# A change to a kernel

A Trainium2 kernel in Tile for eight cores. Each change is traced through the code before it is run; then its result is given, and at the end why.

## The inputs

From the reference program:

~~~python
D_MODEL = 1024
BATCH = 1
SEQ = 256
DEPTH = 2
ATTN_HEAD_DIM = 64
ATTN_GROUPS = ((128, 1), (512, 4), (2048, 16))
ATTN_HEADS_PER_GROUP = 4
ATTN_HEADS = ATTN_HEADS_PER_GROUP * len(ATTN_GROUPS)
ATTN_WIDTH = ATTN_HEADS * ATTN_HEAD_DIM
ATTN_OUT_WIDTH = ATTN_HEADS_PER_GROUP * ATTN_HEAD_DIM
BAND_BLOCK = 128
CONV_WIDTH = 3 * D_MODEL // 4
CONV_K = 3
HGRN_HEAD_DIM = 128
HGRN_WIDTH = 3 * D_MODEL // 4
HGRN_HEADS = HGRN_WIDTH // HGRN_HEAD_DIM
HGRN_CHUNK = 64
LB_FLOOR = 1e-30
N_BRANCHES = 3
SPLIT_SIZES = (ATTN_WIDTH,) * 3 + (CONV_WIDTH,) * 3 + (HGRN_WIDTH,) * 4 + (D_MODEL,) * N_BRANCHES
IN_COLS = sum(SPLIT_SIZES)
D_FF_DENSE = 2816
N_EXPERTS = 8
TOP_K = 2
D_FF_EXPERT = 3584
N_DENSE = (DEPTH + 1) // 2
N_MOE = DEPTH // 2
RMS_EPS = 1e-6
NEG_BIG = -1e30
kernel_name = "hybrid_dilated_attn_shortconv_hgrn2_moe"
_drawn_inputs = setup_float32
def setup_float32(seed: int = 0) -> dict:
    key = jax.random.key(0)
    ks = jax.random.split(key, 22)
    f32 = jnp.float32
    def nrm(k, shape, fan_in):
        return jax.random.normal(k, shape, f32) * (fan_in ** -0.5)
    def gain(k, shape):
        return 1.0 + 0.1 * jax.random.normal(k, shape, f32)
    return {
        "x": jax.random.normal(ks[0], (BATCH, SEQ, D_MODEL), f32),
        "attn_norm": gain(ks[1], (DEPTH, D_MODEL)),
        "ffn_norm": gain(ks[2], (DEPTH, D_MODEL)),
        "w_in": nrm(ks[3], (DEPTH, D_MODEL, IN_COLS), D_MODEL),
        "q_norm": gain(ks[4], (DEPTH, ATTN_HEAD_DIM)),
        "k_norm": gain(ks[5], (DEPTH, ATTN_HEAD_DIM)),
        "conv_w": nrm(ks[6], (DEPTH, CONV_K, CONV_WIDTH), CONV_K),
        "hgrn_lower_bounds": 0.5 * jax.random.normal(ks[7], (DEPTH, HGRN_WIDTH), f32),
        "hgrn_out_norm": gain(ks[8], (DEPTH, HGRN_HEAD_DIM)),
        "w_proj_a": nrm(ks[9], (DEPTH, ATTN_OUT_WIDTH, D_MODEL), ATTN_OUT_WIDTH),
        "w_proj_b": nrm(ks[10], (DEPTH, CONV_WIDTH, D_MODEL), CONV_WIDTH),
        "w_proj_c": nrm(ks[11], (DEPTH, HGRN_WIDTH, D_MODEL), HGRN_WIDTH),
        "w_out": nrm(ks[12], (DEPTH, D_MODEL, D_MODEL), D_MODEL),
        "dense_w1": nrm(ks[13], (N_DENSE, D_MODEL, D_FF_DENSE), D_MODEL),
        "dense_w3": nrm(ks[14], (N_DENSE, D_MODEL, D_FF_DENSE), D_MODEL),
        "dense_w2": nrm(ks[15], (N_DENSE, D_FF_DENSE, D_MODEL), D_FF_DENSE),
        "router_w": nrm(ks[16], (N_MOE, D_MODEL, N_EXPERTS), D_MODEL),
        "moe_w1": nrm(ks[17], (N_MOE, N_EXPERTS, D_MODEL, D_FF_EXPERT), D_MODEL),
        "moe_w3": nrm(ks[18], (N_MOE, N_EXPERTS, D_MODEL, D_FF_EXPERT), D_MODEL),
        "moe_w2": nrm(ks[19], (N_MOE, N_EXPERTS, D_FF_EXPERT, D_MODEL), D_FF_EXPERT),
    }
def setup_float32(seed=0):
    import zlib
    import numpy as np
    out = dict(_drawn_inputs(seed))
    spreads = {}
    factors = {'k_norm': 2.928, 'hgrn_lower_bounds': 3.389}
    for name, (base, spread) in spreads.items():
        noise = np.random.default_rng([zlib.crc32(name.encode()), seed]).standard_normal(out[name].shape)
        drawn = base * np.exp(spread * noise) if base else spread * noise
        out[name] = __import__('jax').numpy.asarray(drawn.astype(out[name].dtype))
    for name, factor in factors.items():
        out[name] = (out[name] * factor).astype(out[name].dtype)
    return out
def setup_inputs():
    return {k: jnp.asarray(v).astype(jnp.bfloat16) for k, v in setup_float32(0).items()}
~~~

## The kernel

This version passes the check below. Parts that the changes do not touch are left out, as marked.

~~~python
import numpy as np
import ml_dtypes
import concourse.bass as bass
from concourse import mybir
BF = mybir.dt.bfloat16
F32 = mybir.dt.float32
I32 = mybir.dt.int32
F16 = mybir.dt.float16
ALU = mybir.AluOpType
ACT = mybir.ActivationFunctionType
AX = mybir.AxisListType
EPS = 1e-6
LEVELS = (64, 32, 16, 8, 4, 2, 1)
CAP = 96
MOE_BUFS = 7
TURN = 12
LN_SHIFT = float(2.0 ** 40)
BIG = 43.0
LN_OFF = float(40.0 * np.log(2.0))
GROUP = [list(range(8))]
AXES = ("core_a", "core_b", "hbm")
def input_shard_spec():
# ... lines 23 to 34 left out
def _hgrn_constants():
# ... lines 36 to 43 left out
    iota = np.tile(np.arange(3 * CAP), (128, 1))
# ... lines 45 to 48 left out
def _attention_bias():
    t = np.arange(256)[:, None]
    s = np.arange(256)[None, :]
    out = []
    for window, d in ((128, 1), (512, 4), (2048, 16)):
        ok = (s <= t) & ((t - s) % d == 0) & ((t - s) // d <= window // d)
        out.append(np.where(ok, 0.0, -1e30))
    b = np.stack(out, axis=1).astype(np.float32)
    return b.reshape(2, 128, 768)
def kernel(tc, ins, outs):
# ... lines 59 to 61 left out
    c_f16 = nc.inline_tensor(hf_np, name="c_f16")
    c_b16 = nc.inline_tensor(hb_np.astype(bf), name="c_b16")
    c_bias = nc.inline_tensor(_attention_bias().astype(bf), name="c_bias")
    import contextlib
    es = contextlib.ExitStack()
    with es:
        ent = es.enter_context
        cst = ent(tc.sbuf_pool(name="cst", bufs=1))
        wts = ent(tc.sbuf_pool(name="wts", bufs=1))
        moe = ent(tc.sbuf_pool(name="moe", bufs=MOE_BUFS))
        wk = ent(tc.sbuf_pool(name="wk", bufs=1))
# ... lines 73 to 75 left out
        def bank(chain="h", dt=F32):
            pool = {"h": psh, "a": psa, "c": psc}[chain]
            n = 512 if dt == F32 else 1024
            return pool.tile([128, n], dt, name="b" + chain, tag="b" + chain)
        mm = nc.tensor.matmul
        V, S, P = nc.vector, nc.scalar, nc.gpsimd
        def after(inst, earlier):
            tc.add_manual_dep(inst.ins, earlier.ins.name, mybir.DependencyInfo(mybir.DependencyClass.NoSync, mybir.DependencyReason.DATA), reason="order")
            return inst
        xin = wk.tile([128, 2, 1024], BF, name="xin", tag="t0")
        xv = ins["x"][0].rearrange("(a p) f -> p a f", p=128)
        for a in range(2):
            nc.sync.dma_start(out=xin[:, a, :], in_=xv[:, a, :])
        pid = nc.sync.partition_id()
        head = pid % 6
        slot = pid // 2
        qhalf = pid % 2
        vpid = nc.vector.partition_id()
        small = ent(nc.allow_non_contiguous_dma(reason="small parameter vectors"))
        bulk = []
        def load(out, in_):
            d = nc.sync.dma_start(out=out, in_=in_)
            if bulk:
                after(d, bulk[-1])
            if len(bulk) >= 4:
                tc.add_manual_dep(d.ins, bulk[-4].ins.name, mybir.DependencyInfo(mybir.DependencyClass.Sync, mybir.DependencyReason.DATA), reason="pace")
            bulk.append(d)
            return d
        def halves(out, in_):
            n = out.shape[1] // 2
            load(out[:, 0:n], in_[:, 0:n])
            load(out[:, n:], in_[:, n:])
        W = {}
        def load_proj(l):
            w = ins["w_in"][l].rearrange("(k p) f -> p k f", p=128)
            hg = wts.tile([128, 8, 4, 128], BF, name="w_hg", tag="w_hg")
            for j in range(3):
                halves(hg[:, :, j, :], w[:, :, bass.ds(4608 + j * 768 + head * 128, 128)])
            at = wts.tile([128, 8, 3, 3, 64], BF, name="w_at", tag="w_at")
            for j in (1, 2, 0):
                for g in range(3):
                    load(at[:, :, j, g, :], w[:, :, bass.ds(j * 768 + g * 256 + slot * 64, 64)])
            cv = wts.tile([128, 8, 3, 96], BF, name="w_cv", tag="w_cv")
            for j in range(3):
                load(cv[:, :, j, :], w[:, :, bass.ds(2304 + j * 768 + pid * 96, 96)])
            halves(hg[:, :, 3, :], w[:, :, bass.ds(6912 + head * 128, 128)])
            W[l] = (hg, at, cv)
        def load_gates(l):
            w = ins["w_in"][l].rearrange("(k p) f -> p k f", p=128)
            gt = wts.tile([128, 8, 3, 128], BF, name="w_gt", tag="w_gt")
            for j in range(3):
                halves(gt[:, :, j, :], w[:, :, bass.ds(7680 + j * 1024 + pid * 128, 128)])
            W[l] += (gt,)
        def load_merge(l):
            wpa = wts.tile([64, 4, 128], BF, name="wpa", tag="wpa")
            load(wpa[:], ins["w_proj_a"][l].rearrange("(h e) f -> e h f", e=64))
            wpb = wts.tile([96, 8, 128], BF, name="wpb", tag="wpb")
            load(wpb[:], ins["w_proj_b"][l].rearrange("(k p) f -> p k f", p=96))
            wpc = wts.tile([128, 6, 128], BF, name="wpc", tag="wpc")
            load(wpc[:], ins["w_proj_c"][l].rearrange("(k p) f -> p k f", p=128))
            wo = wts.tile([128, 8, 128], BF, name="wo", tag="wo")
            halves(wo[:], ins["w_out"][l].rearrange("(k p) f -> p k f", p=128))
            W[l] += (wpa, wpb, wpc, wo)
        ones = cst.tile([128, 128], BF, name="ones")
        nc.vector.memset(ones[:], 1.0)
        ones4 = cst.tile([128, 512], BF, name="ones4")
        nc.vector.memset(ones4[:], 1.0)
        def warm(n, src=None, chain="c"):
            b = bank(chain)
            src = ones[:] if src is None else src
            for _ in range(n):
                mm(b[:, 0:256], src, ones4[0:src.shape[0], 0:256], start=True, stop=True, skip_group_check=True)
        warm(18)
        hb = cst.tile([128, hb_np.shape[1]], BF, name="hb")
        ident, trib, MASK = hb[:, 0:128], hb[:, 128:256], hb[:, 256:704]
        hf = cst.tile([128, hf_np.shape[1]], F16, name="hf")
        M_KQ, M_GT, M_LE, iota = hf[:, 0:896], hf[:, 896:1024], hf[:, 1024:1152], hf[:, 1152:1152 + 3 * CAP]
        gr = cst.tile([32, 128], BF, name="gr")
# ... lines 154 to 157 left out
        og_b = cst.tile([128, 2], BF, name="og_b")
        qkg = cst.tile([64, 4], BF, name="qkg")
        for l in range(2):
            nc.gpsimd.dma_start(out=qkg[:, l:l + 1], in_=ins["q_norm"][l].rearrange("(p o) -> p o", o=1))
            nc.gpsimd.dma_start(out=qkg[:, 2 + l:3 + l], in_=ins["k_norm"][l].rearrange("(p o) -> p o", o=1))
            nc.gpsimd.dma_start(out=og_b[:, l:l + 1], in_=ins["hgrn_out_norm"][l].rearrange("(p o) -> p o", o=1))
        nc.gpsimd.dma_start(out=hf[:], in_=c_f16[:, :])
        nc.gpsimd.dma_start(out=hb[:, 128:704], in_=c_b16[:, 128:704])
        load_proj(0)
        xsb = wk.tile([128, 2, 128], BF, name="xsb")
        load(xsb[:], xv[:, :, bass.ds(pid * 128, 128)])
        abias = cst.tile([128, 768], BF, name="abias")
        load(abias[:], c_bias[:, :, :].rearrange("h t s -> (h t) s")[bass.ds(qhalf * 128, 128), :])
        cw_b = cst.tile([96, 6], BF, name="cw_b")
        for l in range(2):
            load(cw_b[:, 3 * l:3 * l + 3], ins["conv_w"][l].rearrange("j c -> c j")[bass.ds(pid * 96, 96), :])
        lbb = cst.tile([128, 2, 128], BF, name="lbb")
        for l in range(2):
            load(lbb[:, l, :], ins["hgrn_lower_bounds"][l:l + 1, bass.ds(head * 128, 128)].broadcast_to([128, 128]))
        gf = cst.tile([128, 4, 8], F32, name="gf")
# ... lines 178 to 180 left out
        gown = cst.tile([128, 4], F32, name="gown")
        qks = cst.tile([64, 2], F32, name="qks")
        nc.vector.scalar_tensor_tensor(out=qks[:], in0=qkg[:, 0:2], scalar=0.125, in1=qkg[:, 2:4], op0=ALU.mult, op1=ALU.mult)
        ogn = cst.tile([128, 2], F32, name="ogn")
        V.tensor_scalar(out=ogn[:], in0=og_b[:], scalar1=-1.0, scalar2=None, op0=ALU.mult)
        cw = cst.tile([96, 6], F32, name="cw")
        nc.vector.tensor_copy(cw[:], cw_b[:])
        eps_t = cst.tile([128, 1], F32, name="eps_t")
        nc.vector.memset(eps_t[:], EPS)
        onesf = cst.tile([128, 128], F32, name="onesf")
        P.memset(onesf[:], 1.0)
        identf = cst.tile([128, 128], F32, name="identf")
        P.tensor_copy(identf[:], ident)
        V.tensor_copy(gown[:], gf[:, :, bass.ds(vpid, 1)].rearrange("p l o -> p (l o)"))
        def softplus(out, in_):
            S.activation(out=out, in_=in_, func=ACT.Exp)
            return S.activation(out=out, in_=out, func=ACT.Ln, bias=1.0)
        def sigmoid_neg(out, in_):
            V.tensor_scalar(out=out, in0=in_, scalar1=BIG, scalar2=None, op0=ALU.min)
            softplus(out, out)
            return S.activation(out=out, in_=out, func=ACT.Exp, scale=-1.0)
        def flat(n, name):
            return moe.tile([128, n], BF, name=name, tag=name[:4])
        def load_dense():
            w1 = flat(4096, "mw13_1")[:, 0:2816].rearrange("p (k f) -> p k f", k=8)
            w3 = flat(4096, "mw13_2")[:, 0:2816].rearrange("p (k f) -> p k f", k=8)
            halves(w1, ins["dense_w1"][0].rearrange("(k p) f -> p k f", p=128))
            halves(w3, ins["dense_w3"][0].rearrange("(k p) f -> p k f", p=128))
            w2 = [flat(2048, "mw2x_1").rearrange("p (k f) -> p k f", k=2), flat(2048, "mw2x_2")]
            halves(w2[0], ins["dense_w2"][0][0:256, :].rearrange("(k p) f -> p k f", p=128))
            load(w2[1][0:96, 0:1024], ins["dense_w2"][0][256:352, :])
            W["dense"] = (w1, w3, [w2[0][:, 0, :], w2[0][:, 1, :], w2[1][:, 0:1024]])
        rwo = cst.tile([128, 8], BF, name="rwo")
        zeros = cst.tile([128, 128], BF, name="zeros")
        P.memset(zeros[:], 0.0)
        G = 14
        def load_moe(g, start=None, tiles=None):
            put = start or (lambda out, in_: halves(out, in_))
            w13, w2 = tiles or (flat(4096, "mw13"), flat(2048, "mw2x"))
            w13 = w13[:, 0:4096].rearrange("p (c k f) -> p c k f", c=2, k=8)
            w2 = w2[:, 0:2048].rearrange("p (k f) -> p k f", k=2)
            cs = bass.ds(256 * g, 256)
            put(out=w13[:, 0], in_=ins["moe_w1"][0, 0].rearrange("(k p) f -> p k f", p=128)[:, :, cs])
            put(out=w13[:, 1], in_=ins["moe_w3"][0, 0].rearrange("(k p) f -> p k f", p=128)[:, :, cs])
            put(out=w2, in_=ins["moe_w2"][0, 0][cs, :].rearrange("(k p) f -> p k f", p=128))
            return w13[:, 0], w13[:, 1], w2
        @contextlib.contextmanager
        def exchanges(dsts):
            with tc.collective(replica_groups=GROUP, shared_outs=[d[:] for d in dsts], sems=len(dsts)) as cc:
                sems, incs = list(cc.sems), {}
                def start(i, src, **how):
                    incs[i] = cc.remote_dma_broadcast_einops(dsts[i][:], src, remote_sem=sems[i], **(how or {"repeat": "R p f -> S p R f"}))
                def land(i):
                    cc.wait_inc(sems[i], incs[i], acquire=[dsts[i][:]])
                def send(i, src, **how):
                    start(i, src, **how)
                    land(i)
                yield start, land, send, cc.rebase
        load_merge(0)
        load_gates(0)
        load_dense()
        ss = wk.tile([128, 2], F32, name="ss", tag="ss")
        for a in range(2):
            junk = wk.tile([128, 1024], BF, name="junk", tag="ec")
            S.activation(out=junk[:], in_=xin[:, a, :], func=ACT.Square, accum_out=ss[:, a:a + 1])
        xg = wk.tile([128, 8, 260], BF, name="xg", tag="xg", bufs=2)
        tbs = [bank("h", BF), bank("a", BF)]
        for a in range(2):
            for k in range(8):
                nc.tensor.transpose(tbs[k // 4][:, (k % 4) * 256 + a * 128:(k % 4) * 256 + a * 128 + 128], xin[:, a, k * 128:k * 128 + 128], ident)
        warm(8)
        for k in range(8):
            V.tensor_scalar(out=xg[:, k, 0:256], in0=tbs[k // 4][:, (k % 4) * 256:(k % 4) * 256 + 256], scalar1=gf[:, 0, k:k + 1], scalar2=None, op0=ALU.mult)
        xs = wk.tile([128, 256], F32, name="xs", tag="xs", bufs=2)
        def own_slice():
            b = bank("c", BF)
            for a in range(2):
                nc.tensor.transpose(b[:, a * 128:a * 128 + 128], xsb[:, a, :], ident)
            V.tensor_copy(xs[:], b[:, 0:256])
        def rms(ss):
            r = wk.tile([128, 2], F32, name="rcol", tag="rcol")
            S.activation(out=r[:], in_=ss[:], func=ACT.Ln, scale=1.0 / 1024, bias=eps_t[:])
            S.activation(out=r[:], in_=r[:], func=ACT.Exp, scale=-0.5)
            return r
        def gathered(xg):
            ss = wk.tile([128, 2], F32, name="ss", tag="ss")
            V.tensor_reduce(out=ss[:], in_=xg[:, :, 256:260].rearrange("p r (h a) -> p a r h", a=2), axis=AX.XY, op=ALU.add)
            return rms(ss)
        def spread(rcol, on=None):
            dr = wk.tile([128, 2, 128], F32, name="dr", tag="dr")
            rb = bank("c")
            for a in range(2):
                (on or P).tensor_scalar(out=dr[:, a, :], in0=ident, scalar1=rcol[:, a:a + 1], scalar2=None, op0=ALU.mult)
                mm(rb[:, a * 128:a * 128 + 128], onesf[:], dr[:, a, :], start=True, stop=True, skip_group_check=True)
            rrow = wk.tile([128, 256], F32, name="rrow", tag="rrow")
            S.activation(out=rrow[:], in_=rb[:, 0:256], func=ACT.Copy)
            return rrow[:]
        def mixer(l, xg, xs, rcol, gi):
            hg, at, cv, wpa, wpb, wpc, wo, gt = W[l]
            sig = wk.tile([128, 2, 256], F32, name="sig", tag="sig")
            sf = wk.tile([128, 2, 256], F32, name="sf", tag="sf")
            qs = wk.tile([128, 2, 128], BF, name="qs", tag="qs")
            vv = wk.tile([128, 2, 128], BF, name="vv", tag="vv")
# ... lines 284 to 291 left out
            rneg = wk.tile([128, 2], F32, name="rneg", tag="rneg")
            V.tensor_scalar(out=rneg[:], in0=rcol[:], scalar1=-1.0, scalar2=None, op0=ALU.mult)
            xgo = wk.tile([128, 8, 128], BF, name="xgo", tag="t0")
            V.tensor_copy(xgo[:], xg[:, :, bass.ds(vqh * 128, 128)])
            rkv = wk.tile([128, 3, 1], F32, name="rkv", tag="rkv")
# ... lines 297 to 299 left out
            for a in range(3):
                pb = bank("a")
                for k in range(8):
                    if a < 2:
                        mm(pb[:, 0:384], xg[:, k, a * 128:a * 128 + 128], at[:, k, 1:3, :, :], start=k == 0, stop=k == 7)
                    else:
                        mm(pb[:, 0:192], xgo[:, k, :], at[:, k, 0, :, :], start=k == 0, stop=k == 7)
# ... lines 307 to 315 left out
            lh = wk.tile([128, 2, 128], F16, name="lh", tag="lh")
# ... lines 317 to 323 left out
            kb = wk.tile([128, 2, 128], BF, name="kb", tag="kb")
            V.tensor_scalar(out=kb[:], in0=f, scalar1=-1.0, scalar2=1.0, op0=ALU.mult, op1=ALU.add)
            rrow = spread(rcol)
            def gate(n, lo, lhs):
                pb = bank("c")
                for j in range(n):
                    for k in range(8):
                        mm(pb[:, j * 256:j * 256 + 256], lhs(j)[:, k, :], xg[:, k, 0:256], start=k == 0, stop=k == 7, skip_group_check=True)
                z = sg[:, lo:lo + n, :]
                for j in range(n):
                    zj = z[:, j, :]
                    V.scalar_tensor_tensor(out=zj, in0=pb[:, j * 256:j * 256 + 256], scalar=-1.0, in1=rrow, op0=ALU.mult, op1=ALU.mult)
                    if lo == 0:
                        V.tensor_scalar(out=gm[:], in0=zj, scalar1=BIG, scalar2=None, op0=ALU.min)
                    else:
                        V.tensor_scalar(out=zj, in0=zj, scalar1=BIG, scalar2=None, op0=ALU.min)
                if lo == 0:
                    S.activation(out=z[:, 0, :], in_=gm[:], func=ACT.Exp)
                    S.activation(out=z[:, 0, :], in_=z[:, 0, :], func=ACT.Ln, bias=1.0)
                    S.activation(out=z[:, 0, :], in_=z[:, 0, :], func=ACT.Exp, scale=-1.0)
                    return
                softplus(z, z)
                S.activation(out=z, in_=z, func=ACT.Exp, scale=-1.0)
            gm = wk.tile([128, 256], F32, name="gm", tag="gm")
            sg = wk.tile([128, 4, 256], F32, name="sg", tag="sg")
            gate(1, 0, lambda j: hg[:, :, 3, :])
            V.tensor_tensor(out=gm[:], in0=gm[:], in1=sg[:, 0, :], op=ALU.mult)
            va = wk.tile([128, 2, 3, 64], BF, name="va", tag="va")
            sqa = wk.tile([128, 3, 3, 64], F32, name="sqa", tag="sqa")
            rq = wk.tile([128, 3, 3], F32, name="rq", tag="rq")
# ... lines 354 to 361 left out
            nrm = wk.tile([128, 9, 64], BF, name="nrm", tag="nrm")
            for a, pb in enumerate(apb):
                V.tensor_tensor(out=nrm[:, a * 3:a * 3 + 3, :], in0=pb[:, 0:192].rearrange("p (g e) -> p g e", g=3), in1=rq[:, a, :].unsqueeze(2).broadcast_to([128, 3, 64]), op=ALU.mult)
            kT = wk.tile([64, 3, 2, 128], BF, name="kT", tag="kT")
            qT = wk.tile([64, 3, 128], BF, name="qT", tag="qT")
# ... lines 367 to 377 left out
            mx = wk.tile([128, 2], F32, name="mx", tag="mx")
# ... lines 379 to 387 left out
            nmax = wk.tile([128, 1], F32, name="nmax", tag="nmax")
            V.tensor_scalar(out=nmax[:], in0=mx[:, 0:1], scalar1=mx[:, 1:2], scalar2=-1.0, op0=ALU.max, op1=ALU.mult)
            pr = wk.tile([128, 768], BF, name="pr", tag="pr")
            dd = wk.tile([128, 2], F32, name="dd", tag="dd")
# ... lines 392 to 394 left out
            den = wk.tile([128, 1], F32, name="den", tag="den")
            V.tensor_tensor(out=den[:], in0=dd[:, 0:1], in1=dd[:, 1:2], op=ALU.add)
            V.reciprocal(out=den[:], in_=den[:])
            dg = wk.tile([128, 128], BF, name="dg", tag="dg")
            V.tensor_scalar(out=dg[:], in0=ident, scalar1=den[:], scalar2=None, op0=ALU.mult)
            pT = wk.tile([128, 768], BF, name="pT", tag="pT")
            for lo, hi in ((0, 4), (4, 6)):
                pt = bank("a")
                for j in range(lo, hi):
                    mm(pt[:, (j - lo) * 128:(j - lo) * 128 + 128], pr[:, j * 128:j * 128 + 128], dg[:], start=True, stop=True, skip_group_check=True)
                if lo == 0:
                    V.tensor_copy(pT[:, 0:384], pt[:, 0:384])
                    S.activation(out=pT[:, 384:512], in_=pt[:, 384:512], func=ACT.Copy)
                else:
                    S.activation(out=pT[:, 512:768], in_=pt[:, 0:256], func=ACT.Copy)
            ob = bank("a")
            for j in range(6):
                mm(ob[0:64, 0:128], va[:, j % 2, j // 2, :], pT[:, j * 128:j * 128 + 128], start=j == 0, stop=j == 5)
            ma = wk.tile([64, 128], BF, name="ma", tag="ma")
            V.tensor_copy(ma[:], ob[0:64, 0:128])
            QE = wk.tile([128, 2, 7, 128], BF, name="QE", tag="QE")
            KE = wk.tile([128, 2, 7, 128], BF, name="KE", tag="KE")
            kqT = wk.tile([128, 2, 2, 128], BF, name="kqT", tag="kqT")
            lT = wk.tile([128, 2, 128], BF, name="lT", tag="lT")
            for a in range(2):
                E = wk.tile([128, 8, 128], BF, name="E", tag="E", bufs=2)
# ... lines 421 to 434 left out
            sc = wk.tile([128, 2, 576], BF, name="sc", tag="sc")
            scL = wk.tile([128, 128], BF, name="scL", tag="scL")
# ... lines 437 to 457 left out
            for j, o in ((0, c1[0:96, 0:256]), (2, c1[0:96, 256:512]), (1, c2[0:96, 0:256])):
                for k in range(8):
                    mm(o, cv[:, k, j, :], xg[:, k, 0:256], start=k == 0, stop=k == 7, skip_group_check=True)
            xc = wk.tile([96, 3, 256], F32, name="xc", tag="xc")
            V.tensor_tensor(out=xc[:, 0:2, :], in0=c1[0:96, :].rearrange("p (c t) -> p c t", c=2), in1=rrow[0:96].unsqueeze(1).broadcast_to([96, 2, 256]), op=ALU.mult)
            V.tensor_tensor(out=xc[:, 2, :], in0=c2[0:96, 0:256], in1=rrow[0:96], op=ALU.mult)
            u = wk.tile([96, 2, 256], F32, name="u", tag="u")
            P.tensor_tensor(out=u[:, 0, :], in0=xc[:, 0, :], in1=xc[:, 1, :], op=ALU.mult)
            V.tensor_scalar(out=u[:, 1, :], in0=u[:, 0, :], scalar1=cw[:, 3 * l:3 * l + 1], scalar2=None, op0=ALU.mult)
            for j in (1, 2):
                V.scalar_tensor_tensor(out=u[:, 1, j:], in0=u[:, 0, :256 - j], scalar=cw[:, 3 * l + j:3 * l + j + 1], in1=u[:, 1, j:], op0=ALU.mult, op1=ALU.add)
            mb = wk.tile([96, 256], BF, name="mb", tag="mb")
            V.tensor_tensor(out=mb[:], in0=u[:, 1, :], in1=xc[:, 2, :], op=ALU.mult)
            if l:
                load_more(0)
            sqo = wk.tile([128, 256], BF, name="sqo", tag="sqo")
# ... lines 474 to 476 left out
            rn = wk.tile([128, 256], F32, name="rn", tag="rn")
# ... lines 478 to 480 left out
            mc = wk.tile([128, 256], BF, name="mc", tag="mc")
            V.tensor_tensor(out=mc[:], in0=gm[:], in1=rn[:], op=ALU.mult)
            eb = wk.tile([96, 8, 256], BF, name="eb", tag="eb")
            ec = wk.tile([128, 8, 256], BF, name="ec", tag="ec")
            ea = wk.tile([64, 8, 128], BF, name="ea", tag="ea")
            em = wk.tile([128, 8, 256], BF, name="em", tag="t0")
            xn = wk.tile([128, 8, 292 if l else 260], BF, name="xg", tag="xg", bufs=2)
# ... lines 488 to 493 left out
        def merge(l, xg, xs, gi, rrow, gate, sg, eb, ea, ec, em, xn, send):
# ... lines 495 to 502 left out
            mg = wk.tile([128, 3, 256], F32, name="mg", tag="xc")
            def branch(i, pairs):
                y = bank("ahc"[i])
                for n, (w, e) in enumerate(pairs):
                    mm(y[:, 0:256], w, e, start=n == 0, stop=n == len(pairs) - 1)
                V.tensor_tensor(out=mg[:, i, :], in0=y[:, 0:256], in1=sg[:, 1 + i, :], op=ALU.mult)
# ... lines 509 to 513 left out
            mgb = wk.tile([128, 256], BF, name="mgb", tag="mgb")
# ... lines 515 to 521 left out
        def residual(xs, delta, gi, xg, send, route=False):
            xn = wk.tile([128, 256], F32, name="xs", tag="xs", bufs=2)
            V.tensor_tensor(out=xn[:], in0=delta, in1=xs[:], op=ALU.add)
            warm(5)
            n = 18 if route else 2
            xb = wk.tile([128, 256 + 2 * n], BF, name="xb", tag="xb")
            sq = wk.tile([128, 256], BF, name="sq", tag="sqo")
            S.activation(out=sq[:], in_=xn[:], func=ACT.Square)
            xh = wk.tile([128, 256], BF, name="xh", tag="mgb") if route else xb
            V.tensor_scalar(out=xh[:, 0:256], in0=xn[:], scalar1=gown[:, gi:gi + 1], scalar2=None, op0=ALU.mult)
            st = bank("a")
            if route:
                tb = bank("a", BF)
                for a in range(2):
                    nc.tensor.transpose(tb[:, a * 128:a * 128 + 128], xh[:, a * 128:a * 128 + 128], ident)
                S.activation(out=xb[:, 0:256], in_=tb[:, 0:256], func=ACT.Copy)
            for a in range(2):
                cols = slice(a * 128, a * 128 + 128)
                mm(st[:, a:a + 1], sq[:, cols], ones[:, 0:1], start=True, stop=True, skip_group_check=True)
                if route:
                    mm(st[:, 2 + 8 * a:10 + 8 * a], xh[:, cols], rwo[:], start=True, stop=True, skip_group_check=True)
            V.tensor_copy(xb[:, 256:256 + n], st[:, 0:n])
            V.tensor_tensor(out=xb[:, 256 + n:], in0=st[:, 0:n], in1=xb[:, 256:256 + n], op=ALU.subtract)
            send(xb[:])
            warm(16, xb[:, 132:260])
            return (xg, xn) if route else (xg, xn, gathered(xg))
        def dense(xg, xs, rcol, gi):
            ey = wk.tile([128, 8, 256], BF, name="ey", tag="ec")
            xn = wk.tile([128, 8, 260], BF, name="xg", tag="xg", bufs=2)
            with exchanges([ey, xn]) as (start, land, send, _):
                return dense_body(xg, xs, rcol, gi, ey, xn, send)
        def dense_body(xg, xs, rcol, gi, ey, xn, send):
            w1, w3, w2 = W["dense"]
            rrow = spread(rcol, V)
            act = wk.tile([128, 3, 256], BF, name="act", tag="pr")
            for j in range(3):
# ... lines 558 to 562 left out
                h = wk.tile([128, 2, 256], F32, name="h13", tag="E", bufs=2)
# ... lines 564 to 566 left out
            my = wk.tile([128, 8, 256], BF, name="my", tag="sg")
# ... lines 568 to 583 left out
            for r in range(8):
                mm(xd[:, 0:256], ident, ey[:, r, :], start=r == 0, stop=r == 7)
            return residual(xs, xd[:, 0:256], gi, xn, lambda xb: send(1, xb))
        vqh = vpid % 2
        state = mixer(0, xg, xs, rms(ss), 2)
        state = dense(*state, 1)
        load_proj(1)
        load(rwo[:], ins["router_w"][0][bass.ds(pid * 128, 128), :])
        mw = [load_moe(g) for g in range(3)]
# ... lines 593 to 595 left out
        def load_more(part):
            def over(tag, n):
                return wts.tile([128, n], BF, name=tag + "_m", tag=tag)
            if part == 0:
                mw.append(load_moe(MOE_BUFS, tiles=(over("w_hg", 4096), over("w_cv", 2304))))
                return
            mw.append(load_moe(MOE_BUFS + 1, tiles=(over("w_at", 4608), over("w_gt", 3072))))
            mw.extend(load_moe(g) for g in range(MOE_BUFS + 2, G))
        lbv = cst.tile([128, 128], F32, name="lbv")
        oml = cst.tile([128, 128], F32, name="oml")
        V.tensor_tensor(out=lbv[:], in0=lbb[:, 0, :], in1=lbb[:, 1, :], op=ALU.subtract)
        sigmoid_neg(lbv[:], lbv[:])
        V.tensor_scalar(out=oml[:], in0=lbv[:], scalar1=-1.0, scalar2=1.0, op0=ALU.mult, op1=ALU.add)
        V.tensor_scalar(out=lbv[:], in0=lbv[:], scalar1=1e-30, scalar2=None, op0=ALU.max)
        xg, xs = mixer(1, *state, 3)
        def cleared(chain, stop=False):
            y = [bank(chain), bank(chain)]
            for b in y:
                mm(b[:, :], zeros[:], ones4[:], start=True, stop=stop, skip_group_check=True)
            return y
        yt = cleared("c")
        warm(12, chain="a")
        ls = wk.tile([128, 18], F32, name="ls")
        V.tensor_reduce(out=ls[:], in_=xg[:, :, 256:292].rearrange("p r (h c) -> p c r h", h=2), axis=AX.XY, op=ALU.add)
        lo = ls[:, 2:18].rearrange("p (a e) -> p a e", a=2)
        rcol = rms(ls[:, 0:2])
        top = wk.tile([128, 2, 8], F32, name="top")
        for a in range(2):
            V.max(out=top[:, a, :], in_=lo[:, a, :])
        selb = wk.tile([128, 2, 8], BF, name="selb")
        V.tensor_tensor(out=selb[:], in0=lo, in1=top[:, :, 1:2].broadcast_to([128, 2, 8]), op=ALU.is_ge)
        pb = bank("h")
# ... lines 628 to 632 left out
        own = wk.tile([128, 2, 2, 1], F32, name="own")
        V.tensor_tensor(out=own[:, 1], in0=selb[:, :, bass.ds(vpid, 1)], in1=rcol[:].unsqueeze(2), op=ALU.mult)
        pos = wk.tile([128, 3, 8], F32, name="pos")
        V.tensor_copy(pos[:].rearrange("p a e -> p (a e)"), pb[:, 0:24])
        V.tensor_copy(own[:, 0], pos[:, 0:2, bass.ds(vpid, 1)])
        def dispatch(places):
            pm = wk.tile([128, 2, CAP], BF, name="pm", tag="pm")
            for a in range(2):
                V.tensor_scalar(out=pm[:, a, :], in0=places, scalar1=own[:, 0, a, :], scalar2=own[:, 1, a, :], op0=ALU.is_equal, op1=ALU.mult)
            hgT = wk.tile([128, 8, CAP], BF, name="hgT", tag="pT")
            for c in range(2):
                b = bank("h")
                for d in range(4):
                    for a in range(2):
                        dd = c * 4 + d
                        mm(b[:, d * CAP:d * CAP + CAP], xg[:, dd, a * 128:a * 128 + 128], pm[:, a, :], start=a == 0, stop=a == 1, skip_group_check=True)
                dst = hgT[:, c * 4:c * 4 + 4, :].rearrange("p d t -> p (d t)")
                if c:
                    S.activation(out=dst, in_=b[:, 0:4 * CAP], func=ACT.Copy)
                else:
                    V.tensor_copy(dst, b[:, 0:4 * CAP])
            return hgT
        def hidden(hgT, w1, w3):
            hb = bank("h")
            for c, w in ((0, w1), (1, w3)):
                for j in range(2):
                    o = hb[:, (2 * c + j) * CAP:(2 * c + j) * CAP + CAP]
                    for k in range(8):
                        mm(o, w[:, k, j * 128:j * 128 + 128], hgT[:, k, :], start=k == 0, stop=k == 7, skip_group_check=True)
            si = wk.tile([128, 2 * CAP], F32, name="si", tag="si", bufs=2)
            S.activation(out=si[:], in_=hb[:, 0:2 * CAP], func=ACT.Silu)
            act = wk.tile([128, 2, CAP], BF, name="ea_act", tag="ea_act", bufs=3)
            V.tensor_tensor(out=act[:].rearrange("p j t -> p (j t)"), in0=hb[:, 2 * CAP:4 * CAP], in1=si[:], op=ALU.mult)
            return act
        def second(yo, act, w2, last=False):
            for j in range(2):
                for c in range(2):
                    mm(yo[c][0:CAP, :], act[:, j, :], w2[:, j, c * 512:c * 512 + 512], start=False, stop=last and j == 1, skip_group_check=True)
        def second_t(yt, act, w2, last=False):
            for j in range(2):
                for d in range(8):
                    mm(yt[d // 4][:, d % 4 * CAP:d % 4 * CAP + CAP], w2[:, j, d * 128:d * 128 + 128], act[:, j, :], start=False, stop=last and j == 1 and d % 4 == 3, skip_group_check=True)
        def slots_out(yo):
            yb = wk.tile([CAP, 1024], BF, name="yb", tag="u")
            V.tensor_copy(yb[:, 0:512], yo[0][0:CAP, :])
            S.activation(out=yb[:, 512:1024], in_=yo[1][0:CAP, :], func=ACT.Copy)
            return yb
        def first_pass(between):
            acts = []
            for g in range(G):
                acts.append(hidden(hgT, mw[g][0], mw[g][1]))
                if g == TURN + 1:
                    yo = cleared("a")
                    for c in range(2):
                        for d in range(4):
                            mm(yo[c][0:CAP, d * 128:d * 128 + 128], ytb[:, c * 4 + d, :], ident, start=False, stop=False, skip_group_check=True)
                if 0 < g <= TURN:
                    second_t(yt, acts[g - 1], mw[g - 1][2], last=g == TURN)
                elif g:
                    second(yo, acts[g - 1], mw[g - 1][2])
                if g == TURN:
                    ytb = wk.tile([128, 8, CAP], BF, name="ytb", tag="kT")
                    V.tensor_copy(ytb[:, 0:4, :].rearrange("p d t -> p (d t)"), yt[0][:, 0:4 * CAP])
                    S.activation(out=ytb[:, 4:8, :].rearrange("p d t -> p (d t)"), in_=yt[1][:, 0:4 * CAP], func=ACT.Copy)
                between(g)
            second(yo, acts[-1], mw[-1][2], last=True)
            return slots_out(yo)
        hgT = dispatch(iota[:, 0:CAP])
        ex = wk.tile([128, 2, 9], F32, name="ex")
        V.tensor_tensor(out=ex[:, :, 0:8], in0=lo, in1=top[:, :, 0:1].broadcast_to([128, 2, 8]), op=ALU.subtract)
        V.tensor_tensor(out=ex[:, :, 8:9], in0=top[:, :, 1:2], in1=top[:, :, 0:1], op=ALU.subtract)
        V.tensor_tensor(out=ex[:], in0=ex[:], in1=rcol[:].unsqueeze(2).broadcast_to([128, 2, 9]), op=ALU.mult)
        last_exp = S.activation(out=ex[:], in_=ex[:], func=ACT.Exp)
        after(S.preload_act_table_set("silu_and_others"), last_exp)
        dn = wk.tile([128, 2, 1], F32, name="dn")
        V.tensor_scalar(out=dn[:], in0=ex[:, :, 8:9], scalar1=1.0, scalar2=None, op0=ALU.add)
        V.reciprocal(out=dn[:], in_=dn[:])
        comb = wk.tile([128, 2, 8], F32, name="comb")
        V.tensor_tensor(out=comb[:], in0=ex[:, :, 0:8], in1=selb[:], op=ALU.mult)
        V.tensor_tensor(out=comb[:], in0=comb[:], in1=dn[:].broadcast_to([128, 2, 8]), op=ALU.mult)
        cmax = wk.tile([1, 1], F32, name="cmax")
        V.tensor_reduce(out=cmax[:], in_=pos[0:1, 2, :], axis=AX.X, op=ALU.max)
        cnt = wk.tile([1, 1], I32, name="cnt")
        V.tensor_copy(cnt[:], cmax[:])
        pgT = wk.tile([CAP, 8, 256], BF, name="pgT", tag="sg")
        def gated(e2):
            tb = bank("a", BF)
            for e in (e2, e2 + 1):
                pg = wk.tile([128, 2, CAP], BF, name="pg", tag="pg", bufs=2)
                for a in range(2):
                    V.tensor_scalar(out=pg[:, a, :], in0=iota[:, 0:CAP], scalar1=pos[:, a, e:e + 1], scalar2=comb[:, a, e:e + 1], op0=ALU.is_equal, op1=ALU.mult)
                    o = (e - e2) * 256 + a * 128
                    nc.tensor.transpose(tb[0:CAP, o:o + 128], pg[:, a, :], ident)
            V.tensor_copy(pgT[:, e2:e2 + 2, :].rearrange("p e t -> p (e t)"), tb[0:CAP, 0:512])
        xt = wk.tile([128, 256], F32, name="xt", tag="rrow")
        def own_tokens():
            b = bank("a")
            for a in range(2):
                mm(b[:, a * 128:a * 128 + 128], xs[:, a * 128:a * 128 + 128], identf[:], start=True, stop=True, skip_group_check=True)
            V.tensor_copy(xt[:], b[:, 0:256])
        def between(g):
            if 2 <= g < 6:
                gated(2 * g - 4)
            if g == 7:
                own_tokens()
        yb = first_pass(between)
        n = nc.values_load(cnt[0:1, 0:1], min_val=0, max_val=256)
        ry = wk.tile([CAP, 8, 128], BF, name="ry", tag="eb")
        rx = wk.tile([128, 8, 2, 128], BF, name="rx", tag="xg", bufs=2)
        eo = wk.tile([128, 8, 256], BF, name="eo", tag="ec")
        start, land, send, fresh = ent(exchanges([ry, rx, eo]))
        start(0, yb[:], rearrange="R p (S f) -> S p R f")
        warm(4, yb[:, 896:1024], "a")
        with tc.If(n > CAP):
            ym = wk.tile([128, 2, 1024], BF, name="ym", tag="xc")
            V.memset(ym[:], 0.0)
            gx = wk.tile([128, 2, 1], F32, name="gx")
            V.tensor_copy(gx[:], comb[:, :, bass.ds(vpid, 1)])
            with tc.For_i(1, 3, 1) as i:
                places = iota[:, bass.ds(i * CAP, CAP)]
                hgT = dispatch(places)
                yo = cleared("c")
                with tc.For_i(0, G, 1) as g:
                    w1, w3, w2 = load_moe(g, nc.sync.dma_start)
                    second(yo, hidden(hgT, w1, w3), w2)
                yx = slots_out(yo)
                px = wk.tile([128, 2, CAP], BF, name="px", tag="pg", bufs=2)
# ... lines 760 to 763 left out
                pxT = wk.tile([CAP, 256], BF, name="pxT", tag="pm")
# ... lines 765 to 779 left out
        fo = wk.tile([128, 256], BF, name="fo")
# ... lines 781 to 783 left out
        V.tensor_tensor(out=fo[:], in0=fb[:, 0:256], in1=xt[:], op=ALU.add)
        send(2, fo[:])
        oo = wk.tile([128, 2, 8, 128], BF, name="oo", tag="t0")
# ... lines 787 to 793 left out
~~~

## The check

Each version is built for the chip and then run in the instruction-level simulator with its race detector on. The run must end, and the outputs must be finite and agree with the reference within bounds. A version can fail by a data race, a semaphore race, a deadlock, NaN or inf, wrong values, a read of memory that it has not written, or a refusal by the build. The simulator fills memory that was never written with NaN and refuses most reads of bytes that still belong to an earlier tile. Tile gives a tile its slot at its first write; tiles of one tag take their slots in the order in which the code first writes them, while other ready work may be reordered; a deadlock over slots is found when the kernel is built.

## Change 1, to the kernel above

~~~diff
--- before.py
+++ after.py
@@ -13,7 +13,6 @@
 LEVELS = (64, 32, 16, 8, 4, 2, 1)
 CAP = 96
 MOE_BUFS = 7
-TURN = 12
 LN_SHIFT = float(2.0 ** 40)
 BIG = 43.0
 LN_OFF = float(40.0 * np.log(2.0))
@@ -111,10 +110,15 @@
             hg = wts.tile([128, 8, 4, 128], BF, name="w_hg", tag="w_hg")
             for j in range(3):
                 halves(hg[:, :, j, :], w[:, :, bass.ds(4608 + j * 768 + head * 128, 128)])
+            if l == 0:
+                load(hf[:, 0:1152], c_f16[:, 0:1152])
             at = wts.tile([128, 8, 3, 3, 64], BF, name="w_at", tag="w_at")
             for j in (1, 2, 0):
                 for g in range(3):
                     load(at[:, :, j, g, :], w[:, :, bass.ds(j * 768 + g * 256 + slot * 64, 64)])
+            if l == 0:
+                load(hb[:, 128:704], c_b16[:, 128:704])
+                load(abias[:], c_bias[:, :, :].rearrange("h t s -> (h t) s")[bass.ds(qhalf * 128, 128), :])
             cv = wts.tile([128, 8, 3, 96], BF, name="w_cv", tag="w_cv")
             for j in range(3):
                 load(cv[:, :, j, :], w[:, :, bass.ds(2304 + j * 768 + pid * 96, 96)])
@@ -161,13 +165,8 @@
             nc.gpsimd.dma_start(out=qkg[:, l:l + 1], in_=ins["q_norm"][l].rearrange("(p o) -> p o", o=1))
             nc.gpsimd.dma_start(out=qkg[:, 2 + l:3 + l], in_=ins["k_norm"][l].rearrange("(p o) -> p o", o=1))
             nc.gpsimd.dma_start(out=og_b[:, l:l + 1], in_=ins["hgrn_out_norm"][l].rearrange("(p o) -> p o", o=1))
-        nc.gpsimd.dma_start(out=hf[:], in_=c_f16[:, :])
-        nc.gpsimd.dma_start(out=hb[:, 128:704], in_=c_b16[:, 128:704])
+        abias = cst.tile([128, 768], BF, name="abias")
         load_proj(0)
-        xsb = wk.tile([128, 2, 128], BF, name="xsb")
-        load(xsb[:], xv[:, :, bass.ds(pid * 128, 128)])
-        abias = cst.tile([128, 768], BF, name="abias")
-        load(abias[:], c_bias[:, :, :].rearrange("h t s -> (h t) s")[bass.ds(qhalf * 128, 128), :])
         cw_b = cst.tile([96, 6], BF, name="cw_b")
         for l in range(2):
             load(cw_b[:, 3 * l:3 * l + 3], ins["conv_w"][l].rearrange("j c -> c j")[bass.ds(pid * 96, 96), :])
@@ -185,13 +184,15 @@
         V.tensor_scalar(out=ogn[:], in0=og_b[:], scalar1=-1.0, scalar2=None, op0=ALU.mult)
         cw = cst.tile([96, 6], F32, name="cw")
         nc.vector.tensor_copy(cw[:], cw_b[:])
+        taps = cst.tile([96, 6, 96], BF, name="taps")
+        for j in range(6):
+            P.tensor_scalar(out=taps[:, j, :], in0=ident[0:96, 0:96], scalar1=cw[:, j:j + 1], scalar2=None, op0=ALU.mult)
         eps_t = cst.tile([128, 1], F32, name="eps_t")
         nc.vector.memset(eps_t[:], EPS)
         onesf = cst.tile([128, 128], F32, name="onesf")
         P.memset(onesf[:], 1.0)
         identf = cst.tile([128, 128], F32, name="identf")
         P.tensor_copy(identf[:], ident)
-        V.tensor_copy(gown[:], gf[:, :, bass.ds(vpid, 1)].rearrange("p l o -> p (l o)"))
         def softplus(out, in_):
             S.activation(out=out, in_=in_, func=ACT.Exp)
             return S.activation(out=out, in_=out, func=ACT.Ln, bias=1.0)
@@ -238,6 +239,7 @@
                 yield start, land, send, cc.rebase
         load_merge(0)
         load_gates(0)
+        load(hf[:, 1152:], c_f16[:, 1152:])
         load_dense()
         ss = wk.tile([128, 2], F32, name="ss", tag="ss")
         for a in range(2):
@@ -250,7 +252,14 @@
                 nc.tensor.transpose(tbs[k // 4][:, (k % 4) * 256 + a * 128:(k % 4) * 256 + a * 128 + 128], xin[:, a, k * 128:k * 128 + 128], ident)
         warm(8)
         for k in range(8):
-            V.tensor_scalar(out=xg[:, k, 0:256], in0=tbs[k // 4][:, (k % 4) * 256:(k % 4) * 256 + 256], scalar1=gf[:, 0, k:k + 1], scalar2=None, op0=ALU.mult)
+            src = tbs[k // 4][:, (k % 4) * 256:(k % 4) * 256 + 256]
+            if k % 2:
+                S.activation(out=xg[:, k, 0:256], in_=src, func=ACT.Copy, scale=gf[:, 0, k:k + 1])
+            else:
+                V.tensor_scalar(out=xg[:, k, 0:256], in0=src, scalar1=gf[:, 0, k:k + 1], scalar2=None, op0=ALU.mult)
+        xsb = wk.tile([128, 2, 128], BF, name="xsb")
+        V.tensor_copy(xsb[:], xin[:, :, bass.ds(vpid * 128, 128)])
+        V.tensor_copy(gown[:], gf[:, :, bass.ds(vpid, 1)].rearrange("p l o -> p (l o)"))
         xs = wk.tile([128, 256], F32, name="xs", tag="xs", bufs=2)
         def own_slice():
             b = bank("c", BF)
@@ -291,8 +300,6 @@
                 warm(16)
             rneg = wk.tile([128, 2], F32, name="rneg", tag="rneg")
             V.tensor_scalar(out=rneg[:], in0=rcol[:], scalar1=-1.0, scalar2=None, op0=ALU.mult)
-            xgo = wk.tile([128, 8, 128], BF, name="xgo", tag="t0")
-            V.tensor_copy(xgo[:], xg[:, :, bass.ds(vqh * 128, 128)])
             rkv = wk.tile([128, 3, 1], F32, name="rkv", tag="rkv")
             V.tensor_copy(rkv[:, 0:2, 0], rcol[:])
             V.tensor_copy(rkv[:, 2, :], rcol[:, bass.ds(vqh, 1)])
@@ -303,7 +310,7 @@
                     if a < 2:
                         mm(pb[:, 0:384], xg[:, k, a * 128:a * 128 + 128], at[:, k, 1:3, :, :], start=k == 0, stop=k == 7)
                     else:
-                        mm(pb[:, 0:192], xgo[:, k, :], at[:, k, 0, :, :], start=k == 0, stop=k == 7)
+                        mm(pb[:, 0:192], xg[:, k, bass.ds(tqh * 128, 128)], at[:, k, 0, :, :], start=k == 0, stop=k == 7)
                 apb.append(pb)
             for a, pb in enumerate(pbs):
                 V.tensor_scalar(out=sig[:, a, :], in0=pb[:, 0:256], scalar1=rneg[:, a:a + 1], scalar2=BIG, op0=ALU.mult, op1=ALU.min)
@@ -324,6 +331,9 @@
             kb = wk.tile([128, 2, 128], BF, name="kb", tag="kb")
             V.tensor_scalar(out=kb[:], in0=f, scalar1=-1.0, scalar2=1.0, op0=ALU.mult, op1=ALU.add)
             rrow = spread(rcol)
+            r2 = wk.tile([96, 256], F32, name="r2", tag="r2")
+            P.tensor_tensor(out=r2[:], in0=rrow[0:96], in1=rrow[0:96], op=ALU.mult)
+            r2row = r2[:]
             def gate(n, lo, lhs):
                 pb = bank("c")
                 for j in range(n):
@@ -334,7 +344,7 @@
                     zj = z[:, j, :]
                     V.scalar_tensor_tensor(out=zj, in0=pb[:, j * 256:j * 256 + 256], scalar=-1.0, in1=rrow, op0=ALU.mult, op1=ALU.mult)
                     if lo == 0:
-                        V.tensor_scalar(out=gm[:], in0=zj, scalar1=BIG, scalar2=None, op0=ALU.min)
+                        P.tensor_scalar(out=gm[:], in0=zj, scalar1=BIG, scalar2=None, op0=ALU.min)
                     else:
                         V.tensor_scalar(out=zj, in0=zj, scalar1=BIG, scalar2=None, op0=ALU.min)
                 if lo == 0:
@@ -347,7 +357,7 @@
             gm = wk.tile([128, 256], F32, name="gm", tag="gm")
             sg = wk.tile([128, 4, 256], F32, name="sg", tag="sg")
             gate(1, 0, lambda j: hg[:, :, 3, :])
-            V.tensor_tensor(out=gm[:], in0=gm[:], in1=sg[:, 0, :], op=ALU.mult)
+            P.tensor_tensor(out=gm[:], in0=gm[:], in1=sg[:, 0, :], op=ALU.mult)
             va = wk.tile([128, 2, 3, 64], BF, name="va", tag="va")
             sqa = wk.tile([128, 3, 3, 64], F32, name="sqa", tag="sqa")
             rq = wk.tile([128, 3, 3], F32, name="rq", tag="rq")
@@ -403,8 +413,7 @@
                 for j in range(lo, hi):
                     mm(pt[:, (j - lo) * 128:(j - lo) * 128 + 128], pr[:, j * 128:j * 128 + 128], dg[:], start=True, stop=True, skip_group_check=True)
                 if lo == 0:
-                    V.tensor_copy(pT[:, 0:384], pt[:, 0:384])
-                    S.activation(out=pT[:, 384:512], in_=pt[:, 384:512], func=ACT.Copy)
+                    S.activation(out=pT[:, 0:512], in_=pt[:], func=ACT.Copy)
                 else:
                     S.activation(out=pT[:, 512:768], in_=pt[:, 0:256], func=ACT.Copy)
             ob = bank("a")
@@ -458,16 +467,18 @@
             for j, o in ((0, c1[0:96, 0:256]), (2, c1[0:96, 256:512]), (1, c2[0:96, 0:256])):
                 for k in range(8):
                     mm(o, cv[:, k, j, :], xg[:, k, 0:256], start=k == 0, stop=k == 7, skip_group_check=True)
-            xc = wk.tile([96, 3, 256], F32, name="xc", tag="xc")
-            V.tensor_tensor(out=xc[:, 0:2, :], in0=c1[0:96, :].rearrange("p (c t) -> p c t", c=2), in1=rrow[0:96].unsqueeze(1).broadcast_to([96, 2, 256]), op=ALU.mult)
-            V.tensor_tensor(out=xc[:, 2, :], in0=c2[0:96, 0:256], in1=rrow[0:96], op=ALU.mult)
-            u = wk.tile([96, 2, 256], F32, name="u", tag="u")
-            P.tensor_tensor(out=u[:, 0, :], in0=xc[:, 0, :], in1=xc[:, 1, :], op=ALU.mult)
-            V.tensor_scalar(out=u[:, 1, :], in0=u[:, 0, :], scalar1=cw[:, 3 * l:3 * l + 1], scalar2=None, op0=ALU.mult)
-            for j in (1, 2):
-                V.scalar_tensor_tensor(out=u[:, 1, j:], in0=u[:, 0, :256 - j], scalar=cw[:, 3 * l + j:3 * l + j + 1], in1=u[:, 1, j:], op0=ALU.mult, op1=ALU.add)
+            xb = wk.tile([96, 2, 256], F32, name="xbb", tag="xc")
+            S.activation(out=xb[:, 0, :], in_=c1[0:96, 0:256], func=ACT.Copy)
+            S.activation(out=xb[:, 1, :], in_=c2[0:96, 0:256], func=ACT.Copy)
+            P.tensor_tensor(out=xb[:, 0, :], in0=xb[:, 0, :], in1=r2row, op=ALU.mult)
+            P.tensor_tensor(out=xb[:, 1, :], in0=xb[:, 1, :], in1=rrow[0:96], op=ALU.mult)
+            u = wk.tile([96, 258], BF, name="uc", tag="u")
+            P.memset(u[:, 0:2], 0.0)
+            V.tensor_tensor(out=u[:, 2:258], in0=c1[0:96, 256:512], in1=xb[:, 0, :], op=ALU.mult)
+            for j in range(3):
+                mm(c2[0:96, 256:512], taps[:, 3 * l + j, :], u[:, 2 - j:258 - j], start=j == 0, stop=j == 2, skip_group_check=True)
             mb = wk.tile([96, 256], BF, name="mb", tag="mb")
-            V.tensor_tensor(out=mb[:], in0=u[:, 1, :], in1=xc[:, 2, :], op=ALU.mult)
+            V.tensor_tensor(out=mb[:], in0=c2[0:96, 256:512], in1=xb[:, 1, :], op=ALU.mult)
             if l:
                 load_more(0)
             sqo = wk.tile([128, 256], BF, name="sqo", tag="sqo")
@@ -585,6 +596,7 @@
                 mm(xd[:, 0:256], ident, ey[:, r, :], start=r == 0, stop=r == 7)
             return residual(xs, xd[:, 0:256], gi, xn, lambda xb: send(1, xb))
         vqh = vpid % 2
+        tqh = nc.tensor.partition_id() % 2
         state = mixer(0, xg, xs, rms(ss), 2)
         state = dense(*state, 1)
         load_proj(1)
@@ -650,8 +662,8 @@
                 if c:
                     S.activation(out=dst, in_=b[:, 0:4 * CAP], func=ACT.Copy)
                 else:
-                    V.tensor_copy(dst, b[:, 0:4 * CAP])
-            return hgT
+                    done = V.tensor_copy(dst, b[:, 0:4 * CAP])
+            return hgT, done
         def hidden(hgT, w1, w3):
             hb = bank("h")
             for c, w in ((0, w1), (1, w3)):
@@ -681,23 +693,20 @@
             acts = []
             for g in range(G):
                 acts.append(hidden(hgT, mw[g][0], mw[g][1]))
-                if g == TURN + 1:
-                    yo = cleared("a")
-                    for c in range(2):
-                        for d in range(4):
-                            mm(yo[c][0:CAP, d * 128:d * 128 + 128], ytb[:, c * 4 + d, :], ident, start=False, stop=False, skip_group_check=True)
-                if 0 < g <= TURN:
-                    second_t(yt, acts[g - 1], mw[g - 1][2], last=g == TURN)
-                elif g:
-                    second(yo, acts[g - 1], mw[g - 1][2])
-                if g == TURN:
+                if g:
+                    second_t(yt, acts[g - 1], mw[g - 1][2], last=g == G - 1)
+                if g == G - 1:
                     ytb = wk.tile([128, 8, CAP], BF, name="ytb", tag="kT")
                     V.tensor_copy(ytb[:, 0:4, :].rearrange("p d t -> p (d t)"), yt[0][:, 0:4 * CAP])
                     S.activation(out=ytb[:, 4:8, :].rearrange("p d t -> p (d t)"), in_=yt[1][:, 0:4 * CAP], func=ACT.Copy)
                 between(g)
-            second(yo, acts[-1], mw[-1][2], last=True)
+            yo = cleared("a")
+            second(yo, acts[-1], mw[-1][2])
+            for c in range(2):
+                for d in range(4):
+                    mm(yo[c][0:CAP, d * 128:d * 128 + 128], ytb[:, c * 4 + d, :], ident, start=False, stop=d == 3, skip_group_check=True)
             return slots_out(yo)
-        hgT = dispatch(iota[:, 0:CAP])
+        hgT, hgT_done = dispatch(iota[:, 0:CAP])
         ex = wk.tile([128, 2, 9], F32, name="ex")
         V.tensor_tensor(out=ex[:, :, 0:8], in0=lo, in1=top[:, :, 0:1].broadcast_to([128, 2, 8]), op=ALU.subtract)
         V.tensor_tensor(out=ex[:, :, 8:9], in0=top[:, :, 1:2], in1=top[:, :, 0:1], op=ALU.subtract)
@@ -720,7 +729,9 @@
             for e in (e2, e2 + 1):
                 pg = wk.tile([128, 2, CAP], BF, name="pg", tag="pg", bufs=2)
                 for a in range(2):
-                    V.tensor_scalar(out=pg[:, a, :], in0=iota[:, 0:CAP], scalar1=pos[:, a, e:e + 1], scalar2=comb[:, a, e:e + 1], op0=ALU.is_equal, op1=ALU.mult)
+                    place = V.tensor_scalar(out=pg[:, a, :], in0=iota[:, 0:CAP], scalar1=pos[:, a, e:e + 1], scalar2=comb[:, a, e:e + 1], op0=ALU.is_equal, op1=ALU.mult)
+                    if e == 0:
+                        after(place, hgT_done)
                     o = (e - e2) * 256 + a * 128
                     nc.tensor.transpose(tb[0:CAP, o:o + 128], pg[:, a, :], ident)
             V.tensor_copy(pgT[:, e2:e2 + 2, :].rearrange("p e t -> p (e t)"), tb[0:CAP, 0:512])
@@ -742,7 +753,7 @@
         eo = wk.tile([128, 8, 256], BF, name="eo", tag="ec")
         start, land, send, fresh = ent(exchanges([ry, rx, eo]))
         start(0, yb[:], rearrange="R p (S f) -> S p R f")
-        warm(4, yb[:, 896:1024], "a")
+        warm(8, yb[:, 896:1024], "a")
         with tc.If(n > CAP):
             ym = wk.tile([128, 2, 1024], BF, name="ym", tag="xc")
             V.memset(ym[:], 0.0)
@@ -750,7 +761,7 @@
             V.tensor_copy(gx[:], comb[:, :, bass.ds(vpid, 1)])
             with tc.For_i(1, 3, 1) as i:
                 places = iota[:, bass.ds(i * CAP, CAP)]
-                hgT = dispatch(places)
+                hgT, _ = dispatch(places)
                 yo = cleared("c")
                 with tc.For_i(0, G, 1) as g:
                     w1, w3, w2 = load_moe(g, nc.sync.dma_start)
~~~

### Trace

1. Hunks in order.
 - `TURN` is deleted.
 - `load_proj(0)` gains loads of `hf[:, 0:1152]`, `hb[:, 128:704]` and `abias`; the two gpsimd loads go, and `abias` is allocated earlier.
 - The `xsb` DMA is dropped.
 - `taps` [96, 6, 96] is built on P; the `gown` copy moves down.
 - `hf[:, 1152:]` is loaded after `load_gates(0)`.
 - The `xg` scaling alternates S and V, and `xsb` is copied from `xin` on V.
 - `xgo` (tag t0) is replaced by a `tqh` slice of `xg` on PE.
 - `r2` is new, two `gm` operations move to P, and the `pT` copy becomes one S instruction.
 - The convolution is rebuilt on PE in `c2[0:96, 256:512]`.
 - `dispatch` returns a pair, `first_pass` turns at the end, `gated` gains an order edge, and `warm` goes from 4 to 8.

2. Constants: who fills `hf`, `hb` and `abias` before they are read? `hf` is 896 + 128 + 128 + 288 = 1440 wide. `M_KQ`, `M_GT` and `M_LE` end at 1152, and `iota` is 1152:1440. The two loads split exactly there and cover every column. `hb` is 704 wide, and 128:704 is loaded as before. `ident` (0:128) is filled in a place not printed, but that write is untouched, since the removed DMA never covered it. `abias`, `hf` and `hb` are all bound before `load_proj(0)` runs, and `l == 0` keeps the second call from reloading them. Each is written in program order before its readers, so Tile gives RAW waits.

3. Could the paced load chain lock? `load` orders each DMA after `bulk[-1]` and waits for `bulk[-4]`. The added loads target `cst` tiles with one slot each and no earlier owner, so none waits for a release. No new edge leads from compute back to a load.

4. `xsb`: the old source was `xv[:, :, pid*128 …]`; the new one is `xin[:, :, bass.ds(vpid * 128, 128)]`. `xin` holds all of `xv`, 1024 columns, so core 7 reads 896:1024 and stays in bounds. `own_slice` is defined after the copy, so every call follows it. `gown` reads `gf`, and its first printed reader is `residual`, much later.

5. Tag t0 was `xin`, `xgo`, `em`; it is now `xin`, `em`. `em` is a shared output. Can a peer write into it while `xin` is still read? The transposes, Square and the `xsb` copy are all traced accessors of `xin`, so its release waits for them. `em` is claimed through `tc.collective` with `shared_outs`, whose ready signals the peers wait for. The handshake that protected `xgo` now protects `xin`.

6. `xg` scaling: S reads PSUM with a [128, 1] scale and writes bf16 SBUF, which ScalarE accepts. S and V read the same `tbs` bank, k = 0 on V and k = 1 on S. The Trainium skill makes concurrent reads of one bank × quadrant by two engines a collision; Tile serializes same-bank pairs of two engines within a tensor, so these are ordered.

7. `tqh` comes from `nc.tensor.partition_id() % 2` and is bound before `mixer(0, …)` is called. The slice is 0:128 or 128:256 of 256 token columns, the same half as `vqh`. A register offset in a stationary operand is new on PE. It starts on an element boundary and steps only within the partition, so no printed rule refuses it; whether the builder accepts it is the residual risk.

8. P operands: is any in PSUM? `rrow` is the SBUF tile that S wrote, `zj` is in `sg`, and `gm`, `xb`, `cw` and `ident` are SBUF. None is PSUM. P-to-P chains such as `xb` work on the same partitions, and Tile supplies waits regardless.

9. Convolution algebra. j = 0 lands in `c1[0:256]`, j = 2 in `c1[256:512]` and j = 1 in `c2[0:256]`. The old u was (j0·r)(j2·r). The new `xb[:, 0]` = j0·r², and u = j2·j0·r², which is equal. The old convolution at t was cw0·u[t] + cw1·u[t−1] + cw2·u[t−2]. The new window `u[:, 2 - j:258 - j]` over a tile whose data starts at column 2 gives u[t−j]; for j = 2 it begins at column 0, and columns 0:2 were zeroed by `P.memset`. j = 0 reads 2:258, the tile's last column. `taps[:, 3*l+j, :]` is diagonal, so its transpose is itself. `mb` = conv·j1·r, as before. Each V product has one PSUM and one SBUF input, so the limit of one PSUM tensor input holds.

10. Does `start=True` on `c2[0:96, 256:512]` harm `c2[0:256]`? It clears bits over the bank, not data, as the Trainium skill says. The j = 1 group would suffer only if unfinished. Its eight matmuls are written earlier, and PE instructions on this bank keep queue order. S's read of `c2[0:256]` shares the bank with PE's later write, so Tile orders that pair too. The columns themselves are 1 KiB of the 2 KiB bank. The declarations of `c1` and `c2` are not printed.

11. Tags: `xbb` takes 2048 bytes of `xc`, less than `mg`. `uc` takes 516 bytes of `u`, less than `yb`'s 2048. Growth is `taps` 1152 plus `r2` 1024 bytes; the total cannot be formed from the printed lines.

12. `pT`: `pt[:]` is 512 fp32 columns, all written by j = 0..3. One S copy fills 0:512, and the second pass fills 512:768.

13. `first_pass`. g = 0: hidden only. g = 1: `second_t` with acts[0]. g = 6: acts[5]. g = 13: acts[12] with `last`, then `ytb` is copied. After the loop `cleared("a")` zeroes two banks, `second` adds acts[13], and eight matmuls add `ytb` transposed. Experts' groups 0..13 are each summed once. The old path likewise passed its partial through a bf16 `ytb`.

14. Is `stop=d == 3` sufficient, being on columns 384:512 only? The sums are already written by each matmul; the skill says `last_mm` acts as 0x0, and the calls carry `skip_group_check=True`. The flags start=False find bits set by `cleared`, so they add. `slots_out` reads after both matmul sets by dependence.

15. Slots: `ea_act` has three, and acts[12] and acts[13] are both within the last three. Chain "a" users, `gated` (g = 2..5) and `own_tokens` (g = 7), have had their last reads traced before `cleared("a")`, so no cycle forms. `ytb` needs 1536 bytes of tag `kT`, whose own size is 3·2·128·2 = 1536.

16. The `after(place, hgT_done)` edge is V to V from an earlier to a later instruction: no cycle. Both callers unpack the pair, and `TURN` has no remaining printed reader. `warm(8, …, "a")` writes only its own bank.

17. Weighing: no fault was found. The riskiest new access is the tap group in the upper half of `c2`; bit-only clearing and the ordering within the bank close it. The doubts left are the PE register-offset operand and unseen space. The forecast is a pass.

Verdict before the run: it passes the check (chance of passing: 83 in 100).

### Result

The version was refused by the build.

~~~text
ValueError: Not enough space for pool "wk" with 79.375 kb per partition, max_allocated=0 in MemoryType.SB. There was 78.375 kb per partition left
Pool allocated at kernel.py:82
~~~

## Trying a fix

The message says that pool `wk` asks for 79.375 kb per partition where 78.375 kb is left, so it is 1 kb too large. In `wk` the change adds `r2`, a [96, 256] F32 tile under its own tag: 256 · 4 = 1024 bytes, exactly the shortfall. In `cst` it adds `taps`, 6 · 96 · 2 = 1152 bytes, which lowers what is left for `wk`. No tag shrinks to pay for them: `t0` still holds `xin` and `em`, and `xc` still holds `ym` of 2 · 1024 · 2 = 4096 bytes. A repair can take 1024 bytes off `wk`. `xbb` uses only 2048 bytes of `xc`; a third plane makes 3072, still under `ym`, so the square of `rrow` fits there, beside its only reader.

~~~diff
--- before.py
+++ after.py
@@ -332,7 +332,4 @@
             V.tensor_scalar(out=kb[:], in0=f, scalar1=-1.0, scalar2=1.0, op0=ALU.mult, op1=ALU.add)
             rrow = spread(rcol)
-            r2 = wk.tile([96, 256], F32, name="r2", tag="r2")
-            P.tensor_tensor(out=r2[:], in0=rrow[0:96], in1=rrow[0:96], op=ALU.mult)
-            r2row = r2[:]
             def gate(n, lo, lhs):
                 pb = bank("c")
@@ -468,5 +465,7 @@
                 for k in range(8):
                     mm(o, cv[:, k, j, :], xg[:, k, 0:256], start=k == 0, stop=k == 7, skip_group_check=True)
-            xb = wk.tile([96, 2, 256], F32, name="xbb", tag="xc")
+            xb = wk.tile([96, 3, 256], F32, name="xbb", tag="xc")
+            r2row = xb[:, 2, :]
+            P.tensor_tensor(out=r2row, in0=rrow[0:96], in1=rrow[0:96], op=ALU.mult)
             S.activation(out=xb[:, 0, :], in_=c1[0:96, 0:256], func=ACT.Copy)
             S.activation(out=xb[:, 1, :], in_=c2[0:96, 0:256], func=ACT.Copy)
~~~

`wk` falls by 1024 bytes to 78.375 kb, which equals what is left. The third plane of `xbb` is written before Pool reads it and keeps the same values. The fit is exact, so anything that takes further bytes of SBUF would fail. No slot cycle is visible in `xc`, because `mg` comes only after the convolution has read `xb`. A pass is likelier than not. Chance of passing: 77 in 100.

The patched version passed the check.

The run confirms that 1024 bytes off `wk` suffice and that exact equality is accepted; it was not made on a chip. The patch cures the fault and keeps every part of the change. It gives up the early square: Pool now computes it beside its reader, once the `xc` slot is free. Pool could instead multiply `xb[:, 0, :]` by `rrow[0:96]` twice, with no third plane. The register offset `tqh` passed only as part of the whole.

## Why change 1 failed

The rule is that every tag placed without `offset=` owns its own slots, sized to its largest tile, and that the pools open at the same time must together fit the partition; the limit applied is the one in the message. Before the change `wk` was protected by 1152 spare bytes, exactly what `taps` takes from `cst`. Without `taps`, `r2` would have fitted with 128 bytes to spare.

On a chip. The build refuses this version, so no program exists and nothing reaches a chip.

The trace in hindsight. Step 11 failed. It got both growths right, then closed on "the total cannot be formed from the printed lines", which was assumed and not tried. The tile declarations printed are enough to show the overflow.

With 32-byte rounding, `cst` comes to 11744 bytes, `wts` to 34816 and `moe` to 7 × 12288 = 86016, together 132576. Adding `wk` at 81280 gives 213856, against 212992 for the roughly 208 KiB that the Trainium skill's SBUF page calls usable on trn2. The old kernel already stood at 211680, within 1312 bytes of that figure, so 2176 bytes of new tiles could not pass. The message leaves 80256 bytes beside these 132576, together 212832, which is 160 bytes less than 212992; the printed lines do not show where the 160 go. They are the difference between 1312 here and the 1152 spare bytes above, which follow from the message.

The same step measured `xbb` against `mg`; the `xc` slot is set by `ym`. This changes nothing in the total, and the patched version's third plane fits under either tile. Step 5's list for tag `t0` leaves out `oo`, `oo = wk.tile([128, 2, 8, 128], BF, name="oo", tag="t0")`; at 4096 bytes, the same as `xin` and `em`, it does not change the slot. Step 17 mentioned "unseen space" only as a leftover doubt.

To carry over. When a change adds a tile under a new tag to a kernel whose pools nearly fill SBUF, add up every printed tag in bytes, with the padding and `bufs`, even if the growth is one or two KiB. Count growth in an earlier pool as well, since it takes from what the last pool has left.
